# Gated block with spatial gating, forgetting attention and a SwiGLU feed-forward

A Trainium2 kernel in Tile, and a series of changes to it. Each change is traced through the code, then its result is given.

The kernel streams the large weight matrices through `raw` tiles and splits each into a rounded high part and a remainder, so that `mm3` forms a product from three float32r matmuls. It projects the normalised input, runs spatial gating and eight heads of causal forgetting attention, merges them through `w_o`, and ends with the gate, up and down projections. TensorE accumulates in eight `bank` tiles of PSUM, ScalarE and VectorE evacuate and split, GpSimd does side work in SBUF, and most DMAs go through `nc.sync`. Intermediates live in 60 shared `slot` buffers of 2 KiB, with larger activations and, at the end, the last four split down weights in four `big` buffers, and the other streamed weights in four buffers each of `raw`, `whi` and `wlo`. Data dependencies between tiles and the release of buffers order the engines, and three early preparation steps are pinned to program order.

## The reference

~~~python
import jax, jax.numpy as jnp
from jax import lax
import numpy as np
D_MODEL = 1024
BATCH = 1
SEQ = 512
DEPTH = 1
CHUNK = 128
N_SGU_GROUPS = 8
SGU_WIDTH = D_MODEL
SGU_GROUP_DIM = SGU_WIDTH // N_SGU_GROUPS
N_HEADS = 8
HEAD_DIM = 128
ATTN_WIDTH = N_HEADS * HEAD_DIM
Q_BLOCK = 128
D_FF = -(-8 * D_MODEL // (3 * 256)) * 256
EPS = 1e-6
_IN_SIZES = (SGU_WIDTH, SGU_WIDTH, ATTN_WIDTH, ATTN_WIDTH, ATTN_WIDTH, D_MODEL, D_MODEL, N_HEADS)
IN_WIDTH = sum(_IN_SIZES)
IN_SPLITS = tuple(int(s) for s in np.cumsum(_IN_SIZES)[:-1])
kernel_name = "hybrid_gmlp_fox_gated_block"
def rmsnorm(x, g):
    xf = x.astype(jnp.float32)
    r = lax.rsqrt(jnp.mean(xf * xf, axis=-1, keepdims=True) + EPS)
    return (xf * r * g.astype(jnp.float32)).astype(x.dtype)
def layernorm(x, g):
    xf = x.astype(jnp.float32)
    mu = jnp.mean(xf, axis=-1, keepdims=True)
    xc = xf - mu
    r = lax.rsqrt(jnp.mean(xc * xc, axis=-1, keepdims=True) + EPS)
    return (xc * r * g.astype(jnp.float32)).astype(x.dtype)
def spatial_gating(u, v, w_s, b_s, g_v):
    bsz, seq = v.shape[0], v.shape[1]
    v = layernorm(v, g_v)
    vc = v.reshape(bsz, seq // CHUNK, CHUNK, N_SGU_GROUPS, SGU_GROUP_DIM)
    causal = jnp.tril(jnp.ones((CHUNK, CHUNK), dtype=bool))
    w = jnp.where(causal[None], w_s, jnp.zeros_like(w_s))
    mixed = jnp.einsum('gts,bcsgd->bctgd', w, vc) + b_s.T[None, None, :, :, None]
    return u * mixed.reshape(bsz, seq, SGU_WIDTH)
def forgetting_attention(q, k, v, f_logit, b_f):
    bsz, seq = q.shape[0], q.shape[1]
    def heads(t):
        return t.reshape(bsz, seq, N_HEADS, HEAD_DIM).transpose(0, 2, 1, 3)
    q = heads(q) * (HEAD_DIM ** -0.5)
    k = heads(k)
    v = heads(v)
    log_f = jax.nn.log_sigmoid((f_logit + b_f).astype(jnp.float32))
    c = jnp.cumsum(log_f, axis=1).transpose(0, 2, 1)
    k_pos = jnp.arange(seq)
    def block(i):
        start = i * Q_BLOCK
        qi = lax.dynamic_slice_in_dim(q, start, Q_BLOCK, axis=2)
        ci = lax.dynamic_slice_in_dim(c, start, Q_BLOCK, axis=2)
        s = jnp.einsum('bhqd,bhkd->bhqk', qi, k).astype(jnp.float32)
        s = s + ci[..., None] - c[:, :, None, :]
        q_pos = start + jnp.arange(Q_BLOCK)
        s = jnp.where(k_pos[None, :] <= q_pos[:, None], s, -jnp.inf)
        p = jax.nn.softmax(s, axis=-1).astype(v.dtype)
        return jnp.einsum('bhqk,bhkd->bhqd', p, v)
    out = lax.map(block, jnp.arange(seq // Q_BLOCK))
    return out.transpose(1, 0, 3, 2, 4).reshape(bsz, seq, ATTN_WIDTH)
def swiglu(h, w_gate, w_up, w_down):
    return (jax.nn.silu(h @ w_gate) * (h @ w_up)) @ w_down
def setup_inputs(seed: int = 0) -> dict:
    key = jax.random.key(seed)
    ks = jax.random.split(key, 15)
    f32 = jnp.float32
    def nrm(k, shape, scale):
        return jax.random.normal(k, shape, f32) * scale
    def gain(k, shape):
        return 1.0 + 0.1 * jax.random.normal(k, shape, f32)
    x = jax.random.normal(ks[0], (BATCH, SEQ, D_MODEL), f32)
    mix_pre_g = gain(ks[1], (DEPTH, D_MODEL))
    w_in = nrm(ks[2], (DEPTH, D_MODEL, IN_WIDTH), D_MODEL ** -0.5)
    b_forget = jnp.linspace(1.0, 6.0, N_HEADS, dtype=f32)[None, :] + 0.1 * jax.random.normal(ks[3], (DEPTH, N_HEADS), f32)
    sgu_norm_g = gain(ks[4], (DEPTH, SGU_WIDTH))
    w_spatial = nrm(ks[5], (DEPTH, N_SGU_GROUPS, CHUNK, CHUNK), CHUNK ** -0.5)
    b_spatial = 1.0 + 0.1 * jax.random.normal(ks[6], (DEPTH, N_SGU_GROUPS, CHUNK), f32)
    w_out = nrm(ks[7], (DEPTH, D_MODEL, D_MODEL), D_MODEL ** -0.5)
    mix_post_g = gain(ks[8], (DEPTH, D_MODEL))
    ffn_pre_g = gain(ks[9], (DEPTH, D_MODEL))
    w_gate = nrm(ks[10], (DEPTH, D_MODEL, D_FF), D_MODEL ** -0.5)
    w_up = nrm(ks[11], (DEPTH, D_MODEL, D_FF), D_MODEL ** -0.5)
    w_down = nrm(ks[12], (DEPTH, D_FF, D_MODEL), D_FF ** -0.5)
    ffn_post_g = gain(ks[13], (DEPTH, D_MODEL))
    return {"x": x, "mix_pre_g": mix_pre_g, "w_in": w_in, "b_forget": b_forget,
            "sgu_norm_g": sgu_norm_g, "w_spatial": w_spatial, "b_spatial": b_spatial,
            "w_out": w_out, "mix_post_g": mix_post_g, "ffn_pre_g": ffn_pre_g,
            "w_gate": w_gate, "w_up": w_up, "w_down": w_down, "ffn_post_g": ffn_post_g}
def reference(x, mix_pre_g, w_in, b_forget, sgu_norm_g, w_spatial, b_spatial, w_out,
              mix_post_g, ffn_pre_g, w_gate, w_up, w_down, ffn_post_g):
    for l in range(DEPTH):
        h = rmsnorm(x, mix_pre_g[l])
        proj = h @ w_in[l]
        u, v_s, q, k, v_a, g_a, g_b, f_logit = jnp.split(proj, IN_SPLITS, axis=-1)
        y_a = spatial_gating(jax.nn.gelu(u), jax.nn.gelu(v_s), w_spatial[l], b_spatial[l], sgu_norm_g[l])
        y_b = forgetting_attention(q, k, v_a, f_logit, b_forget[l])
        merged = jax.nn.sigmoid(g_a) * y_a + jax.nn.sigmoid(g_b) * y_b
        x = x + rmsnorm(merged @ w_out[l], mix_post_g[l])
        h = rmsnorm(x, ffn_pre_g[l])
        x = x + rmsnorm(swiglu(h, w_gate[l], w_up[l], w_down[l]), ffn_post_g[l])
    return x
_drawn_inputs = setup_inputs
def setup_inputs(seed=0):
    import zlib
    import numpy as np
    out = dict(_drawn_inputs(seed))
    spreads = {}
    factors = {}
    for name, (base, spread) in spreads.items():
        noise = np.random.default_rng([zlib.crc32(name.encode()), seed]).standard_normal(out[name].shape)
        drawn = base * np.exp(spread * noise) if base else spread * noise
        out[name] = __import__('jax').numpy.asarray(drawn.astype(out[name].dtype))
    for name, factor in factors.items():
        out[name] = (out[name] * factor).astype(out[name].dtype)
    return out
~~~

## The kernel

This version passes the check below.

~~~python
from contextlib import ExitStack
import concourse.bass as bass
import concourse.tile as tile
from concourse import mybir
from concourse._compat import with_exitstack
from concourse.masks import make_identity
F32 = mybir.dt.float32
F32R = mybir.dt.float32r
I32 = mybir.dt.int32
AF = mybir.ActivationFunctionType
ALU = mybir.AluOpType
PSUM = bass.MemoryType.PSUM
DRAM = bass.MemoryType.DRAM
P = 128
S = 512
D = 1024
KC = D // P
NT = S // P
H = 8
FF = 2816
NF = FF // P
HALF = 512
EPS = 1e-6
QSCALE = P ** -0.5
BIG = 1e30
@with_exitstack
def trunk(ctx: ExitStack, tc: tile.TileContext, x, xt, w_n, w_f, w_u, w_ga, w_gb, w_qk,
          w_o, w_gu, w_d, pcol, b_f, w_sp, rows, out):
    nc = tc.nc
    sb = ctx.enter_context(tc.tile_pool(name="sb", bufs=1))
    st = ctx.enter_context(tc.tile_pool(name="st", bufs=1))
    sm = ctx.enter_context(tc.tile_pool(name="sm", bufs=4))
    ps = ctx.enter_context(tc.tile_pool(name="ps", bufs=8, space=PSUM))
    dr = ctx.enter_context(tc.tile_pool(name="dr", bufs=1, space=DRAM))
    NSLOT = 60
    def slot(name, dt=F32, cols=HALF):
        return sb.tile([P, cols], dt, tag="slot", bufs=NSLOT, name=name)
    def big(name):
        return sb.tile([P, 4, HALF], F32R, tag="big", bufs=4, name=name)
    def bank(name):
        return ps.tile([P, HALF], F32, tag="bank", name=name)
    def small(name, n=1):
        return sm.tile([P, n], F32, tag=f"sm{n}", bufs=32, name=name)
    mode = {"pin": False}
    def split(hi, lo, src, scale=None, eng=nc.vector):
        def keep(ins):
            if mode["pin"]:
                tc.keep_in_program_order(ins)
        if scale is None:
            keep(nc.scalar.activation(out=hi, in_=src, func=AF.Copy))
            keep(eng.tensor_tensor(out=lo, in0=src, in1=hi.bitcast(F32), op=ALU.subtract))
        else:
            keep(nc.scalar.activation(out=hi, in_=src, func=AF.Copy, scale=scale))
            keep(nc.vector.scalar_tensor_tensor(
                out=lo, in0=src, scalar=scale, in1=hi.bitcast(F32), op0=ALU.mult, op1=ALU.subtract))
    stream = []
    for kc in range(KC):
        stream.append(("vs", kc, w_n[0, kc]))
    for kc in range(KC):
        stream.append(("va", kc, w_n[1, kc]))
    for j in range(KC):
        stream.append(("u", j, w_u[j]))
    for j in range(KC):
        stream.append(("ga", j, w_ga[j]))
    for j in range(KC - 2):
        stream.append(("gb", j, w_gb[j]))
    for h in range(H):
        stream.append(("q", h, w_qk[h, 0]))
        stream.append(("k", h, w_qk[h, 1]))
        if h < 2:
            stream.append(("gb", KC - 2 + h, w_gb[KC - 2 + h]))
    for pr in range(2):
        for kc in range(KC):
            stream.append((f"o{pr}", kc, w_o[kc]))
    NPRE = 4
    for f in list(range(NF)) + list(range(NPRE)):
        t = "2" if sum(1 for s in stream if s[:2] == ("g", f)) else ""
        stream.append(("g" + t, f, w_gu[f, 0]))
        stream.append(("p" + t, f, w_gu[f, 1]))
    for kc in range(NF):
        stream.append(("d", kc, w_d[kc]))
    index = {(a, b): i for i, (a, b, _) in enumerate(stream)}
    ready = {}
    raws = {}
    state = {"next": 0, "load": 0}
    AHEAD = 3
    NRAW = 4
    RES = 4
    def fetch():
        i = state["load"]
        if i >= len(stream):
            return
        state["load"] = i + 1
        kind, n, src = stream[i]
        raw = st.tile([P, D], F32, tag="raw", bufs=NRAW, name=f"raw_{kind}{n}")
        if i == 0:
            for k in range(2):
                nc.sync.dma_start(out=raw[:, k * HALF:(k + 1) * HALF], in_=src[:, k * HALF:(k + 1) * HALF])
        else:
            nc.sync.dma_start(out=raw, in_=src)
        raws[i] = raw
    def prep_one():
        i = state["next"]
        if i >= len(stream):
            return
        if state["load"] <= i:
            fetch()
        state["next"] = i + 1
        kind, n, src = stream[i]
        raw = raws.pop(i)
        if kind == "d" and n >= NF - RES:
            t = big(f"wd{n}").rearrange("p a b -> p (a b)")
            hi, lo = t[:, :D], t[:, D:]
        else:
            hi = st.tile([P, D], F32R, tag="whi", bufs=4, name=f"whi_{kind}{n}")
            lo = st.tile([P, D], F32R, tag="wlo", bufs=4, name=f"wlo_{kind}{n}")
        small_steps = i == 0 or kind[0] in "qko" or (kind in "gp" and n <= NPRE)
        for k in range(2 if small_steps else 1):
            c = slice(k * HALF, (k + 1) * HALF) if small_steps else slice(0, D)
            pool = kind[0] in "ogp" and small_steps and i % 2 == 1
            split(hi[:, c], lo[:, c], raw[:, c], eng=nc.gpsimd if pool else nc.vector)
        ready[i] = (hi, lo)
        while state["load"] < min(i + 1 + NRAW, len(stream)):
            fetch()
    def unit(kind, n, pump=True):
        i = index[(kind, n)]
        ahead = 1 if kind in "qk" else AHEAD
        while pump and state["next"] <= min(i + ahead, len(stream) - 1):
            prep_one()
        return ready[i]
    def mm3(ps_ap, lh, ll, rh, rl, first, last):
        nc.tensor.matmul(ps_ap, lh, rh, start=first, stop=False)
        nc.tensor.matmul(ps_ap, lh, rl, start=False, stop=False)
        nc.tensor.matmul(ps_ap, ll, rh, start=False, stop=last)
    def rsqrt(e, a, b, name, n=1):
        v, y, w, t = (small(f"{k}_{name}", n) for k in "vywt")
        if n == 1:
            e.tensor_scalar(out=v, in0=a, scalar1=b, scalar2=D * EPS, op0=ALU.add, op1=ALU.add)
        else:
            e.tensor_tensor(out=v, in0=a, in1=b, op=ALU.add)
            e.tensor_scalar(out=v, in0=v, scalar1=D * EPS, scalar2=None, op0=ALU.add)
        e.tensor_scalar(out=y.bitcast(I32), in0=v.bitcast(I32), scalar1=-0.5,
                        scalar2=float(0x5F3759DF + (5 << 23)), op0=ALU.mult, op1=ALU.add)
        e.tensor_scalar(out=w, in0=v, scalar1=-0.5 / D, scalar2=None, op0=ALU.mult)
        for _ in range(3):
            if n == 1:
                e.tensor_scalar(out=t, in0=y, scalar1=y, scalar2=w, op0=ALU.mult, op1=ALU.mult)
                e.tensor_scalar(out=y, in0=t, scalar1=1.5, scalar2=y, op0=ALU.add, op1=ALU.mult)
            else:
                e.tensor_tensor(out=t, in0=y, in1=y, op=ALU.mult)
                e.tensor_tensor(out=t, in0=t, in1=w, op=ALU.mult)
                e.tensor_scalar(out=t, in0=t, scalar1=1.5, scalar2=None, op0=ALU.add)
                e.tensor_tensor(out=y, in0=y, in1=t, op=ALU.mult)
        return y
    pc = sb.tile([P, 2 * KC], F32, name="pc")
    nc.sync.dma_start(out=pc, in_=pcol)
    g_mix = pc[:, 0:KC]
    g_v = pc[:, KC:2 * KC]
    xts, xgh, xgl = [], [], []
    def load_xt(kc):
        t = slot(f"xt{kc}")
        nc.sync.dma_start(out=t, in_=xt[kc * P:(kc + 1) * P, :])
        xts.append(t)
    cold = sb.tile([P, 2 * P], F32, name="cold")
    nc.vector.memset(cold, 0.0)
    first = small("first")
    nc.scalar.activation(out=first, in_=cold[:, :1], func=AF.Copy)
    cb_ = bank("cold")
    for _ in range(4):
        nc.tensor.matmul(cb_[:, :2 * P], cold[:, :P], cold, start=True, stop=True)
    for kc in range(4):
        load_xt(kc)
        fetch()
    for kc in range(4, KC):
        load_xt(kc)
    ident = sb.tile([P, P], F32, name="ident")
    make_identity(nc, ident)
    maskd = sb.tile([P, P], F32, name="maskd")
    nc.gpsimd.memset(maskd, 0.0)
    nc.gpsimd.affine_select(out=maskd, in_=maskd, compare_op=ALU.is_ge, fill=BIG, base=0,
                            pattern=[[-1, P]], channel_multiplier=1)
    bfc = sb.tile([H, 1], F32, name="bfc")
    LO = 32
    wf = sb.tile([P, KC, H], F32, name="wf")
    wf2 = sb.tile([P, KC, LO + H], F32R, name="wf2")
    nc.gpsimd.memset(wf2.bitcast(F32), 0.0)
    wsp, bsb = [], []
    def row(i, name):
        ts_ = []
        for k in range(2):
            t = slot(f"{name}{k}")
            nc.sync.dma_start(out=t, in_=rows[i:i + 1, k * HALF:(k + 1) * HALF].to_broadcast([P, HALF]))
            ts_.append(t)
        return ts_
    def load_spatial():
        for i in range(2):
            t = slot(f"wsp{i}").rearrange("p (g t) -> p g t", g=4)
            nc.sync.dma_start(out=t, in_=w_sp[:, 4 * i:4 * i + 4, :])
            nc.gpsimd.affine_select(out=t, in_=t, compare_op=ALU.is_ge, fill=0.0, base=0,
                                    pattern=[[0, 4], [1, P]], channel_multiplier=-1)
            wsp.append(t)
        bsb.extend(t.rearrange("p (g t) -> p g t", g=4) for t in row(0, "bsb"))
        nc.sync.dma_start(out=bfc, in_=b_f)
        nc.sync.dma_start(out=wf, in_=w_f)
        split(wf2[:, :, :H], wf2[:, :, LO:], wf)
    def xg(kc):
        h_, l_ = slot(f"xgh{kc}", F32R), slot(f"xgl{kc}", F32R)
        split(h_, l_, xts[kc], scale=g_mix[:, kc:kc + 1])
        xgh.append(h_)
        xgl.append(l_)
    def natural(kind, banks, lhs, hook, after, tail=2):
        def part(kc, tb, w, halves=(0, 1)):
            lh, ll = lhs(kc, tb)
            for i in halves:
                c = slice(i * HALF, (i + 1) * HALF)
                mm3(banks[tb][i], lh, ll, w[0][:, c], w[1][:, c], kc == 0, kc == KC - 1)
        for kc in range(KC - tail):
            w = unit(kind, kc)
            hook(kc)
            if kind == "vs" and kc == 0:
                for i in range(2):
                    for tb in range(NT):
                        part(kc, tb, w, (i,))
                continue
            for tb in range(NT):
                part(kc, tb, w)
        ws = []
        for kc in range(KC - tail, KC):
            ws.append(unit(kind, kc, kc == KC - tail))
            hook(kc)
        for tb in range(NT):
            for kc in range(KC - tail, KC):
                part(kc, tb, ws[kc - KC + tail])
            after(tb)
    def lhs_x(kc, tb):
        c = slice(tb * P, (tb + 1) * P)
        return xgh[kc][:, c], xgl[kc][:, c]
    ss2 = sb.tile([P, 2 * NT], F32, name="ss2")
    rx = sb.tile([P, NT], F32, name="rx")
    rdr = dr.tile([S], F32, name="rdr")
    rb = slot("rb")
    xr = {}
    def load_x(tb):
        for i in range(2):
            t = slot(f"xr{tb}{i}")
            nc.sync.dma_start(out=t, in_=x[tb * P:(tb + 1) * P, i * HALF:(i + 1) * HALF])
            xr[tb, i] = t
    def sum_x(tb):
        for i in range(2):
            t = xr.pop((tb, i))
            nc.vector.tensor_tensor_reduce(
                out=t, in0=t, in1=t, scale=1.0, scalar=0.0, op0=ALU.mult, op1=ALU.add,
                accum_out=ss2[:, 2 * tb + i:2 * tb + i + 1])
    def rms_x():
        s2v = ss2.rearrange("p (t i) -> p t i", i=2)
        nc.gpsimd.tensor_copy(out=rx, in_=rsqrt(nc.gpsimd, s2v[:, :, 0], s2v[:, :, 1], "x", NT))
        with nc.allow_non_contiguous_dma(reason="512 numbers"):
            nc.sync.dma_start(out=rdr.rearrange("(t p) -> p t", p=P), in_=rx)
        nc.sync.dma_start(out=rb, in_=rdr.rearrange("(o s) -> o s", o=1).to_broadcast([P, S]))
    def hook_vs(kc):
        if kc + 3 < KC:
            xg(kc + 3)
        if kc == 1:
            for tb in range(NT):
                load_x(tb)
        if 3 <= kc < 7:
            sum_x(kc - 3)
        if kc == 7:
            rms_x()
    vhat = [[slot(f"vh{tb}{i}") for i in range(2)] for tb in range(NT)]
    bst = sb.tile([P, NT, 2, 6], F32, name="bst")
    mv = sb.tile([P, NT, 2], F32, name="mv")
    def gelu_vs(tb):
        for i in range(2):
            nc.scalar.activation(out=vhat[tb][i], in_=bk[tb][i], func=AF.Gelu_apprx_tanh,
                                 scale=rx[:, tb:tb + 1])
            nc.vector.bn_stats(out=bst[:, tb, i, :], in_=vhat[tb][i])
        nc.vector.bn_aggr(out=mv[:, tb, :], in_=bst[:, tb, :, :])
    def norm_vs():
        vv = small("vv", NT)
        nc.gpsimd.tensor_scalar(out=vv, in0=mv[:, :, 1], scalar1=float(D), scalar2=None, op0=ALU.mult)
        zz = small("zz", NT)
        nc.gpsimd.memset(zz, 0.0)
        rv = rsqrt(nc.gpsimd, vv, zz, "v", NT)
        for tb in range(NT):
            for i in range(2):
                nc.vector.tensor_scalar(out=vhat[tb][i], in0=vhat[tb][i], scalar1=mv[:, tb, 0:1],
                                        scalar2=rv[:, tb:tb + 1], op0=ALU.subtract, op1=ALU.mult)
    bk = [[bank(f"vs{tb}{i}") for i in range(2)] for tb in range(NT)]
    mode["pin"] = True
    for kc in range(3):
        xg(kc)
        prep_one()
    mode["pin"] = False
    natural("vs", bk, lhs_x, hook_vs, gelu_vs)
    hth = [big(f"hth{i}") for i in range(2)]
    htl = [big(f"htl{i}") for i in range(2)]
    def hook_va(kc):
        if kc == 1:
            norm_vs()
        if kc == 2:
            load_spatial()
        t = slot(f"ht{kc}")
        nc.vector.scalar_tensor_tensor(out=t, in0=xts[kc], scalar=g_mix[:, kc:kc + 1], in1=rb,
                                       op0=ALU.mult, op1=ALU.mult)
        split(hth[kc // 4][:, kc % 4, :], htl[kc // 4][:, kc % 4, :], t)
    vah, val = [], []
    def split_va(tb):
        for i in range(2):
            h_, l_ = slot(f"vah{tb}{i}", F32R), slot(f"val{tb}{i}", F32R)
            split(h_, l_, bk[tb][i], scale=rx[:, tb:tb + 1])
            vah.append(h_)
            val.append(l_)
    bk = [[bank(f"va{tb}{i}") for i in range(2)] for tb in range(NT)]
    natural("va", bk, lhs_x, hook_va, split_va)
    def feat(kind, n):
        wh, wl = unit(kind, n)
        b = bank(f"{kind}{n}")
        for kc in range(KC):
            c = slice(kc * P, (kc + 1) * P)
            mm3(b, wh[:, c], wl[:, c], hth[kc // 4][:, kc % 4, :], htl[kc // 4][:, kc % 4, :],
                kc == 0, kc == KC - 1)
        return b
    fb = bank("f")
    for kc in range(KC):
        h_, l_ = (t[kc // 4][:, kc % 4, :] for t in (hth, htl))
        if kc == 0:
            nc.tensor.matmul(fb[:LO + H, :], wf2[:, kc, :], h_, start=True, stop=False)
        nc.tensor.matmul(fb[:H, :], wf2[:, kc, :H], l_, start=False, stop=False)
        if kc > 0:
            nc.tensor.matmul(fb[:LO + H, :], wf2[:, kc, :], h_, start=False, stop=kc == KC - 1)
    z, zl = slot("z")[:H, :], slot("zl")[:H, :]
    nc.scalar.activation(out=z, in_=fb[:H, :], func=AF.Identity, bias=bfc)
    nc.scalar.activation(out=zl, in_=fb[LO:LO + H, :], func=AF.Copy)
    nc.vector.tensor_tensor(out=z, in0=z, in1=zl, op=ALU.add)
    za = slot("za")[:H, :]
    nc.scalar.activation(out=za, in_=z, func=AF.Abs)
    nc.scalar.activation(out=za, in_=za, func=AF.Exp, scale=-1.0)
    nc.scalar.activation(out=za, in_=za, func=AF.Ln, bias=1.0)
    nc.vector.scalar_tensor_tensor(out=z, in0=z, scalar=0.0, in1=za, op0=ALU.min, op1=ALU.subtract)
    cs, ones8 = slot("cs")[:H, :], slot("ones8")[:H, :]
    nc.gpsimd.memset(ones8, 1.0)
    nc.vector.tensor_tensor_scan(out=cs, data0=ones8, data1=z, initial=0.0, op0=ALU.mult, op1=ALU.add)
    cdr = dr.tile([H, S], F32, name="cdr")
    nc.scalar.dma_start(out=cdr, in_=cs)
    cq = sb.tile([P, NT, H], F32, name="cq")
    def columns_c():
        cqb = bank("cq")
        for tb in range(NT):
            nc.tensor.transpose(out=cqb[:, tb * H:(tb + 1) * H], in_=cs[:, tb * P:(tb + 1) * P],
                                identity=ident[:H, :H])
        nc.vector.tensor_copy(out=cq, in_=cqb[:, :NT * H])
    ug = []
    for j in range(KC):
        b = feat("u", j)
        t = slot(f"ug{j}")
        nc.scalar.activation(out=t, in_=b, func=AF.Gelu_apprx_tanh)
        if j == 2:
            columns_c()
        ug.append(t)
    ya = []
    for j in range(KC):
        b = feat("ga", j)
        sg = slot(f"sga{j}")
        nc.scalar.activation(out=sg, in_=b, func=AF.Sigmoid)
        mb = bank(f"mix{j}")
        for tb in range(NT):
            nc.tensor.matmul(mb[:, tb * P:(tb + 1) * P],
                             vhat[tb][j // 4][:, (j % 4) * P:(j % 4 + 1) * P], wsp[j // 4][:, j % 4, :],
                             start=True, stop=True)
        y = slot(f"ya{j}")
        nc.vector.scalar_tensor_tensor(
            out=y.rearrange("p (c t) -> p c t", c=NT), in0=mb.rearrange("p (c t) -> p c t", c=NT),
            scalar=g_v[:, j:j + 1], in1=bsb[j // 4][:, j % 4:j % 4 + 1, :].to_broadcast([P, NT, P]),
            op0=ALU.mult, op1=ALU.add)
        nc.gpsimd.tensor_tensor(out=sg, in0=sg, in1=ug[j], op=ALU.mult)
        nc.vector.tensor_tensor(out=y, in0=y, in1=sg, op=ALU.mult)
        ya.append(y)
    sgb = []
    def gate_b(j):
        b = feat("gb", j)
        t = slot(f"sgb{j}")
        nc.scalar.activation(out=t, in_=b, func=AF.Sigmoid)
        sgb.append(t)
    for j in range(KC - 2):
        gate_b(j)
    mgh, mgl = [None] * H, [None] * H
    qk, pend_b, pend_s, pend_t = {}, {}, {}, {}
    def proj_q(h):
        b = feat("q", h)
        h_, l_ = slot(f"qh{h}", F32R), slot(f"ql{h}", F32R)
        nc.scalar.activation(out=h_, in_=b, func=AF.Copy, scale=QSCALE)
        nc.vector.scalar_tensor_tensor(out=l_, in0=b, scalar=QSCALE, in1=h_.bitcast(F32),
                                       op0=ALU.mult, op1=ALU.subtract)
        qk[h] = [h_, l_]
    def proj_k(h):
        b = feat("k", h)
        h_, l_ = slot(f"kh{h}", F32R), slot(f"kl{h}", F32R)
        split(h_, l_, b)
        qk[h] += [h_, l_]
    def bias(h):
        cb = slot(f"cb{h}")
        nc.sync.dma_start(out=cb, in_=cdr[h:h + 1, :].to_broadcast([P, S]))
        pend_b[h] = []
        for i in range(NT):
            n = (i + 1) * P
            dm = slot(f"dm{h}{i}")
            nc.gpsimd.tensor_scalar(out=dm[:, :n], in0=cb[:, :n], scalar1=cq[:, i, h:h + 1],
                                    scalar2=None, op0=ALU.subtract)
            nc.gpsimd.tensor_tensor(out=dm[:, i * P:n], in0=dm[:, i * P:n], in1=maskd, op=ALU.add)
            pend_b[h].append(dm)
    def scores(h):
        qh, ql, kh, kl = qk.pop(h)
        dms = pend_b.pop(h)
        mx, nm, rs, ri = (small(f"{a}{h}", NT) for a in ("mx", "nm", "rs", "ri"))
        sp, pr = [], []
        for i in range(NT):
            n = (i + 1) * P
            dm = dms[i]
            b = bank(f"s{h}{i}")
            m = max(n, 2 * P)
            q_ = slice(i * P, n)
            mm3(b[:, :m], qh[:, q_], ql[:, q_], kh[:, :m], kl[:, :m], True, True)
            nc.vector.tensor_tensor_reduce(out=dm[:, :n], in0=b[:, :n], in1=dm[:, :n], scale=1.0,
                                           scalar=-3e38, op0=ALU.subtract, op1=ALU.max,
                                           accum_out=mx[:, i:i + 1])
            nc.vector.tensor_scalar_mul(nm[:, i:i + 1], mx[:, i:i + 1], -1.0)
            sp.append(dm)
        for i in range(NT):
            n = (i + 1) * P
            nc.scalar.activation(out=sp[i][:, :n], in_=sp[i][:, :n], func=AF.Exp, bias=nm[:, i:i + 1],
                                 accum_out=rs[:, i:i + 1])
        nc.vector.reciprocal(out=ri, in_=rs)
        for i in range(NT):
            n = (i + 1) * P
            nc.vector.tensor_scalar_mul(sp[i][:, :n], sp[i][:, :n], ri[:, i:i + 1])
        pend_s[h] = sp
    def transposes(h):
        sp = pend_s.pop(h)
        pt = []
        for kb in range(NT):
            b = bank(f"pt{h}{kb}")
            for i in range(kb, NT):
                nc.tensor.transpose(out=b[:, (i - kb) * P:(i - kb + 1) * P],
                                    in_=sp[i][:, kb * P:(kb + 1) * P], identity=ident)
            n = (NT - kb) * P
            h_, l_ = slot(f"pth{h}{kb}", F32R), slot(f"ptl{h}{kb}", F32R)
            if kb == NT - 1:
                nc.gpsimd.memset(h_[:, 0:P].bitcast(F32), 0.0)
                nc.gpsimd.memset(l_[:, 0:P].bitcast(F32), 0.0)
                split(h_[:, P:2 * P], l_[:, P:2 * P], b[:, :n])
            else:
                split(h_[:, :n], l_[:, :n], b[:, :n])
            pt.append((h_, l_))
        pend_t[h] = pt
    def values(h):
        pt = pend_t.pop(h)
        b = bank(f"y{h}")
        for kb in range(NT):
            k0 = min(kb, NT - 2) * P
            n = S - k0
            v_ = slice((h % 4) * P, (h % 4 + 1) * P)
            vh, vl = vah[2 * kb + h // 4][:, v_], val[2 * kb + h // 4][:, v_]
            mm3(b[:, k0:], vh, vl, pt[kb][0][:, :n], pt[kb][1][:, :n], kb == 0, kb == NT - 1)
        nc.vector.tensor_tensor(out=sgb[h], in0=b, in1=sgb[h], op=ALU.mult)
    def merge(h):
        nc.gpsimd.tensor_tensor(out=sgb[h], in0=sgb[h], in1=ya[h], op=ALU.add)
        mgh[h], mgl[h] = slot(f"mgh{h}", F32R), slot(f"mgl{h}", F32R)
        split(mgh[h], mgl[h], sgb[h])
    bias(0)
    for h in range(H):
        proj_q(h)
        proj_k(h)
        if h >= 2:
            values(h - 2)
        else:
            gate_b(KC - 2 + h)
        if h >= 1:
            transposes(h - 1)
        scores(h)
        if h + 1 < H:
            bias(h + 1)
        if h >= 2:
            merge(h - 2)
    def lhs_m(kc, tb):
        c = slice(tb * P, (tb + 1) * P)
        return mgh[kc][:, c], mgl[kc][:, c]
    def out_part(kc, tb, w, banks):
        lh, ll = lhs_m(kc, tb)
        for i in range(2):
            c = slice(i * HALF, (i + 1) * HALF)
            mm3(banks[tb][i], lh, ll, w[0][:, c], w[1][:, c], kc == 0, kc == KC - 1)
    def out_pass(pr_, banks, between, after):
        tbs = (2 * pr_, 2 * pr_ + 1)
        for tb in tbs:
            banks[tb] = [bank(f"o{tb}{i}") for i in range(2)]
        for kc in range(KC - 2):
            w = unit(f"o{pr_}", kc)
            for tb in tbs:
                out_part(kc, tb, w, banks)
            between(kc)
        ws = [unit(f"o{pr_}", KC - 2), unit(f"o{pr_}", KC - 1, False)]
        for tb in tbs:
            for kc in (KC - 2, KC - 1):
                out_part(kc, tb, ws[kc - KC + 2], banks)
            after(tb)
    x2 = [[None, None] for _ in range(NT)]
    h2h = [big(f"h2h{i}") for i in range(2)]
    h2l = [big(f"h2l{i}") for i in range(2)]
    g_post, g_pre = row(1, "g_post"), row(2, "g_pre")
    x2n = {}
    def finish_out(tb):
        banks = ob
        ss = small(f"so{tb}", 2)
        xr = []
        for i in range(2):
            t = slot(f"xr2{tb}{i}")
            nc.sync.dma_start(out=t, in_=x[tb * P:(tb + 1) * P, i * HALF:(i + 1) * HALF])
            xr.append(t)
        ts_ = []
        for i in range(2):
            c = slice(i * HALF, (i + 1) * HALF)
            j = slot(f"sq{tb}{i}")
            nc.scalar.activation(out=j, in_=banks[tb][i], func=AF.Square, accum_out=ss[:, i:i + 1])
            t = slot(f"og{tb}{i}")
            nc.vector.tensor_tensor(out=t, in0=banks[tb][i], in1=g_post[i], op=ALU.mult)
            ts_.append(t)
        r = rsqrt(nc.vector, ss[:, 0:1], ss[:, 1:2], f"o{tb}")
        ss = small(f"sx{tb}", 2)
        for i in range(2):
            nc.vector.scalar_tensor_tensor(out=xr[i], in0=ts_[i], scalar=r, in1=xr[i],
                                           op0=ALU.mult, op1=ALU.add)
            x2[tb][i] = xr[i]
            nc.scalar.activation(out=ts_[i], in_=xr[i], func=AF.Square, accum_out=ss[:, i:i + 1])
        r = rsqrt(nc.vector, ss[:, 0:1], ss[:, 1:2], f"x{tb}")
        for i in range(2):
            nc.vector.scalar_tensor_tensor(out=ts_[i], in0=xr[i], scalar=r, in1=g_pre[i],
                                           op0=ALU.mult, op1=ALU.mult)
        x2n[tb] = ts_
    def turn(tb):
        for i in range(2):
            b = bank(f"ht{tb}{i}")
            for k in range(4):
                nc.tensor.transpose(out=b[:, k * P:(k + 1) * P], in_=x2n[tb][i][:, k * P:(k + 1) * P],
                                    identity=ident)
            o = slice(tb * P, (tb + 1) * P)
            bv = b.rearrange("p (k t) -> p k t", k=4)
            split(h2h[i][:, :, o], h2l[i][:, :, o], bv)
    def between0(kc):
        if kc == 0:
            values(H - 2)
            merge(H - 2)
        if kc == 2:
            transposes(H - 1)
        if kc == 4:
            values(H - 1)
            merge(H - 1)
    def between1(kc):
        if kc in (0, 1):
            finish_out(kc)
        if kc == 4:
            turn(0)
    ob = [None] * NT
    out_pass(0, ob, between0, lambda tb: None)
    def after1(tb):
        if tb == NT - 2:
            turn(1)
        else:
            prep_one()
            prep_one()
        finish_out(tb)
    out_pass(1, ob, between1, after1)
    ath, atl = [None] * NF, [None] * NF
    def ffn(f, c, again):
        t = "2" if again else ""
        n = c.stop - c.start
        bs = []
        for kind in ("g", "p"):
            if f == NPRE - 1 and not again:
                turn(2 if kind == "g" else 3)
            wh, wl = unit(kind + t, f)
            b = bank(f"{kind}{t}{f}")
            for kc in range(KC):
                w_ = slice(kc * P, (kc + 1) * P)
                mm3(b[:, :n], wh[:, w_], wl[:, w_], h2h[kc // 4][:, kc % 4, c], h2l[kc // 4][:, kc % 4, c],
                    kc == 0, kc == KC - 1)
            bs.append(b)
        if ath[f] is None:
            ath[f], atl[f] = slot(f"ath{f}", F32R), slot(f"atl{f}", F32R)
        s_ = slot(f"si{f}{t}")
        nc.scalar.activation(out=s_[:, :n], in_=bs[0][:, :n], func=AF.Silu)
        nc.vector.tensor_tensor(out=s_[:, :n], in0=bs[1][:, :n], in1=s_[:, :n], op=ALU.mult)
        split(ath[f][:, c], atl[f][:, c], s_[:, :n])
    for f in range(NF):
        ffn(f, slice(0, 2 * P) if f < NPRE else slice(0, S), False)
    for f in range(NPRE):
        ffn(f, slice(2 * P, S), True)
    g_fpost = row(3, "g_fpost")
    db = [[bank(f"d{tb}{i}") for i in range(2)] for tb in range(NT)]
    def down(kc, tb, i, w):
        o = slice(tb * P, (tb + 1) * P)
        c = slice(i * HALF, (i + 1) * HALF)
        mm3(db[tb][i], ath[kc][:, o], atl[kc][:, o], w[0][:, c], w[1][:, c], kc == 0, kc == NF - 1)
    for kc in range(NF - RES):
        w = unit("d", kc)
        for tb in range(NT):
            for i in range(2):
                down(kc, tb, i, w)
    last = [unit("d", kc) for kc in range(NF - RES, NF)]
    for tb in range(NT):
        end = tb == NT - 1
        ss = small(f"sd{tb}", 2)
        ts_ = [slot(f"dg{tb}{i}") for i in range(2)]
        for i in range(2):
            for kc in range(NF - RES, NF):
                down(kc, tb, i, last[kc - NF + RES])
            j = slot(f"dsq{tb}{i}")
            nc.scalar.activation(out=j, in_=db[tb][i], func=AF.Square, accum_out=ss[:, i:i + 1])
            nc.vector.tensor_tensor(out=ts_[i], in0=db[tb][i], in1=g_fpost[i], op=ALU.mult)
        e = nc.vector if end else nc.gpsimd
        r = rsqrt(e, ss[:, 0:1], ss[:, 1:2], f"d{tb}")
        step = HALF // 2 if end else HALF
        for i in range(2):
            for c0 in range(0, HALF, step):
                c = slice(c0, c0 + step)
                nc.vector.scalar_tensor_tensor(out=ts_[i][:, c], in0=ts_[i][:, c], scalar=r,
                                               in1=x2[tb][i][:, c], op0=ALU.mult, op1=ALU.add)
                q = nc.scalar if end and c0 else nc.sync
                q.dma_start(out=out[tb * P:(tb + 1) * P, i * HALF + c0:i * HALF + c0 + step],
                            in_=ts_[i][:, c])
def kernel(**inputs):
    import concourse.bacc as bacc
    import numpy as np
    from concourse.bass_utils import run_bass_kernel_spmd
    a = {k: np.asarray(v) for k, v in inputs.items()}
    x = a["x"].reshape(S, D)
    w = a["w_in"][0]
    def cols(m):
        n = m.shape[1] // P
        return m.reshape(KC, P, n, P).transpose(2, 1, 0, 3).reshape(n, P, KC * P)
    part = lambda i: w[:, i * D:(i + 1) * D]
    arrays = {
        "x": x,
        "xt": x.T,
        "w_n": np.stack([part(1).reshape(KC, P, D), part(4).reshape(KC, P, D)]),
        "w_f": w[:, 7 * D:].reshape(KC, P, H).transpose(1, 0, 2),
        "w_u": cols(part(0)),
        "w_ga": cols(part(5)),
        "w_gb": cols(part(6)),
        "w_qk": np.stack([cols(part(2)), cols(part(3))], axis=1),
        "w_o": a["w_out"][0].reshape(KC, P, D),
        "w_gu": np.stack([cols(a["w_gate"][0]), cols(a["w_up"][0])], axis=1),
        "w_d": a["w_down"][0].reshape(NF, P, D),
        "pcol": np.concatenate([a["mix_pre_g"][0].reshape(KC, P).T, a["sgu_norm_g"][0].reshape(KC, P).T], axis=1),
        "b_f": a["b_forget"].reshape(H, 1),
        "w_sp": a["w_spatial"][0].transpose(2, 0, 1),
        "rows": np.stack([a["b_spatial"][0].reshape(D), a["mix_post_g"][0], a["ffn_pre_g"][0], a["ffn_post_g"][0]]),
    }
    arrays = {k: np.ascontiguousarray(v) for k, v in arrays.items()}
    nc = bacc.Bacc("TRN2", target_bir_lowering=False, num_devices=1)
    args = [nc.dram_tensor(f"in_{k}", v.shape, mybir.dt.from_np(v.dtype), kind="ExternalInput").ap()
            for k, v in arrays.items()]
    out = nc.dram_tensor("out_y", (S, D), F32, kind="ExternalOutput").ap()
    with tile.TileContext(nc) as tc:
        trunk(tc, *args, out)
    r = run_bass_kernel_spmd(nc, [{f"in_{k}": v for k, v in arrays.items()}], core_ids=[0])
    return r.results[0]["out_y"].reshape(1, S, D)
~~~

## The check

Each version is built for the chip and then run in the instruction-level simulator with its race detector on. The run must end, and the outputs must be finite and agree with the reference within bounds. A version can fail by a data race (a PSUM bank conflict among them), a semaphore race, a deadlock, NaN or inf, wrong values, a read of memory that it has not written, or a refusal by the build. The simulator fills memory that was never written with NaN and refuses most reads of bytes that still belong to an earlier tile. Tile gives a tile its slot at its first write; tiles of one tag take their slots in the order in which the code first writes them, while other ready work may be reordered; a deadlock over slots is found when the kernel is built.

## Change 1, to the kernel above

~~~diff
--- before.py
+++ after.py
@@ -558,14 +558,12 @@
     def between1(kc):
         if kc in (0, 1):
             finish_out(kc)
-        if kc == 4:
-            turn(0)
+        if kc in (4, 5):
+            turn(kc - 4)
     ob = [None] * NT
     out_pass(0, ob, between0, lambda tb: None)
     def after1(tb):
-        if tb == NT - 2:
-            turn(1)
-        else:
+        if tb == NT - 1:
             prep_one()
             prep_one()
         finish_out(tb)
@@ -608,26 +606,21 @@
                 down(kc, tb, i, w)
     last = [unit("d", kc) for kc in range(NF - RES, NF)]
     for tb in range(NT):
-        end = tb == NT - 1
         ss = small(f"sd{tb}", 2)
-        ts_ = [slot(f"dg{tb}{i}") for i in range(2)]
+        ts_ = []
         for i in range(2):
             for kc in range(NF - RES, NF):
                 down(kc, tb, i, last[kc - NF + RES])
             j = slot(f"dsq{tb}{i}")
             nc.scalar.activation(out=j, in_=db[tb][i], func=AF.Square, accum_out=ss[:, i:i + 1])
-            nc.vector.tensor_tensor(out=ts_[i], in0=db[tb][i], in1=g_fpost[i], op=ALU.mult)
-        e = nc.vector if end else nc.gpsimd
-        r = rsqrt(e, ss[:, 0:1], ss[:, 1:2], f"d{tb}")
-        step = HALF // 2 if end else HALF
-        for i in range(2):
-            for c0 in range(0, HALF, step):
-                c = slice(c0, c0 + step)
-                nc.vector.scalar_tensor_tensor(out=ts_[i][:, c], in0=ts_[i][:, c], scalar=r,
-                                               in1=x2[tb][i][:, c], op0=ALU.mult, op1=ALU.add)
-                q = nc.scalar if end and c0 else nc.sync
-                q.dma_start(out=out[tb * P:(tb + 1) * P, i * HALF + c0:i * HALF + c0 + step],
-                            in_=ts_[i][:, c])
+            t = slot(f"dg{tb}{i}")
+            nc.vector.tensor_tensor(out=t, in0=db[tb][i], in1=g_fpost[i], op=ALU.mult)
+            ts_.append(t)
+        r = rsqrt(nc.vector if tb == NT - 1 else nc.gpsimd, ss[:, 0:1], ss[:, 1:2], f"d{tb}")
+        for i in range(2):
+            nc.vector.scalar_tensor_tensor(out=ts_[i], in0=ts_[i], scalar=r, in1=x2[tb][i],
+                                           op0=ALU.mult, op1=ALU.add)
+            nc.sync.dma_start(out=out[tb * P:(tb + 1) * P, i * HALF:(i + 1) * HALF], in_=ts_[i])
 def kernel(**inputs):
     import concourse.bacc as bacc
     import numpy as np
~~~

The change moves `turn(1)` from `after1` into `between1` at `kc == 5`, and rewrites the final loop with later `dg` tile calls and unsplit stores on `nc.sync`. Two things are to be checked: whether `turn(1)` can obtain its banks and finished `x2n[1]` at its new place, and whether each `dg` tile gets a slot and is complete before its store.

`turn(1)` reads `x2n[1]`, which `finish_out(1)` sets in `between1(1)`, four `kc` steps earlier. Of the eight `bank` buffers, the second pass holds four for token blocks 2 and 3. The other four belong to `ob[0]` and `ob[1]`, whose last readers are in `finish_out(0)` and `finish_out(1)`. Both stand earlier and need no later bank, so each `turn` gets its two. `turn(1)` writes columns 128 to 255 of `h2h` and `h2l` before `ffn` reads them. `after1` still calls `prep_one` twice, at `tb == 3` only.

A slot is given at first write, so the order stays `dsq`, `dg`, `dsq`, `dg` per token block. `ath` and `atl` hold at most 44 slots, `x2` 8 and `g_fpost` 2, which leaves at least 6 of 60. A `dsq` is free after its `Square`, a `dg` after its own store. Each `dg` is written over 512 columns, updated in place over 512 and then read by the DMA, so data dependencies order the three. Eight stores cover four row blocks by two halves.

Verdict: it passes the check.

Result: the version passed the check.

## Change 2, to the kernel above

~~~diff
--- before.py
+++ after.py
@@ -62,13 +62,11 @@
         stream.append(("u", j, w_u[j]))
     for j in range(KC):
         stream.append(("ga", j, w_ga[j]))
-    for j in range(KC - 2):
+    for j in range(KC):
         stream.append(("gb", j, w_gb[j]))
     for h in range(H):
         stream.append(("q", h, w_qk[h, 0]))
         stream.append(("k", h, w_qk[h, 1]))
-        if h < 2:
-            stream.append(("gb", KC - 2 + h, w_gb[KC - 2 + h]))
     for pr in range(2):
         for kc in range(KC):
             stream.append((f"o{pr}", kc, w_o[kc]))
@@ -93,9 +91,10 @@
         state["load"] = i + 1
         kind, n, src = stream[i]
         raw = st.tile([P, D], F32, tag="raw", bufs=NRAW, name=f"raw_{kind}{n}")
-        if i == 0:
-            for k in range(2):
-                nc.sync.dma_start(out=raw[:, k * HALF:(k + 1) * HALF], in_=src[:, k * HALF:(k + 1) * HALF])
+        if kind == "f":
+            nc.gpsimd.memset(raw, 0.0)
+            with nc.allow_non_contiguous_dma(reason="eight columns a row"):
+                nc.sync.dma_start(out=raw.rearrange("p (k m) -> p k m", k=KC)[:, :, :H], in_=w_f)
         else:
             nc.sync.dma_start(out=raw, in_=src)
         raws[i] = raw
@@ -114,7 +113,8 @@
         else:
             hi = st.tile([P, D], F32R, tag="whi", bufs=4, name=f"whi_{kind}{n}")
             lo = st.tile([P, D], F32R, tag="wlo", bufs=4, name=f"wlo_{kind}{n}")
-        small_steps = i == 0 or kind[0] in "qko" or (kind in "gp" and n <= NPRE)
+        small_steps = kind[0] in "qko" or (kind in "gp" and n <= NPRE)
+        done = []
         for k in range(2 if small_steps else 1):
             c = slice(k * HALF, (k + 1) * HALF) if small_steps else slice(0, D)
             pool = kind[0] in "ogp" and small_steps and i % 2 == 1
~~~

The change puts all eight `gb` weights before the `q`/`k` pairs in `stream`, adds an `"f"` branch to `fetch`, and loads and splits the first weight whole. Two things are to be checked: whether `whi` and `wlo` keep `gb` 6 and 7 until `gate_b` reads them without blocking later preparation, and whether the first `raw` is fully loaded before its single `split`.

In `stream`, `gb` 0 to 7 now stand at indices 32 to 39, `q0` at 40, `k0` at 41 and `q1` at 42. `gate_b(5)` uses `AHEAD = 3` and prepares up to 40, so the four `whi` and `wlo` pairs hold `gb` 5, 6, 7 and `q0`. `proj_q(0)` looks one ahead and prepares `k0` in the pair that `gate_b(5)` has read. `proj_k(0)` prepares `q1` in the pair of `q0`. `gate_b(6)` finds `state["next"]` at 43 and prepares nothing, and its matmuls free `gb6`. `k1` and `q2` again find pairs already read while `gb7` waits for `gate_b(7)`. Every pair asked for has its readers earlier in the code, so no circle forms.

No entry of `stream` has kind `"f"`, so the first `raw` takes the plain branch: one DMA over 1,024 columns. `small_steps` is false for index 0, so one activation and one subtract read the same 1,024 columns. Both overlap the DMA's write and wait for its completion; the subtract also waits for `hi`.

Verdict: it passes the check.

Result: the version passed the check.

## Change 3, on top of change 1

~~~diff
--- before.py
+++ after.py
@@ -558,8 +558,8 @@
     def between1(kc):
         if kc in (0, 1):
             finish_out(kc)
-        if kc in (4, 5):
-            turn(kc - 4)
+        if kc == 4:
+            turn(0)
     ob = [None] * NT
     out_pass(0, ob, between0, lambda tb: None)
     def after1(tb):
~~~

The change makes `between1` call only `turn(0)`, at `kc == 4`, and leaves the shortened `after1` as it is. Two things are to be checked: whether every column block of `h2h` and `h2l` that `ffn` reads is written by a `turn` call beforehand, and whether each `x2n` entry's slots are released in time for later `slot` tiles.

`turn(tb)` is the only writer of `h2h` and `h2l`, and each call writes the 128 columns from `tb * P`. `between1` now calls `turn(0)`, `after1` holds no `turn`, and `ffn` calls `turn(2)` and `turn(3)` at `f == NPRE - 1`. No line calls `turn(1)`, so columns 128 to 255 are never written. `ffn(0, slice(0, 2 * P), False)` reads columns 0 to 255: the first product of its first `mm3` takes `h2h[0][:, 0, c]`.

The tag `big` has four buffers, which `hth0`, `hth1`, `htl0` and `htl1` held until `feat("k", 7)`. `htl0` loses its last reader first, at the second product of `mm3` with `kc == 3`, and `h2h0` is the first new `big` tile written. The unwritten columns of `h2h0` still belong to the earlier tile, so the read is illegal. On a chip, stale numbers would enter output rows 128 to 255.

`x2n[1]` merely loses its reader. Its two `og` slots are released after `finish_out(1)`, so later `slot` tiles are not held up.

Verdict: it reads memory that it has not written, or goes out of bounds.

Result: the version read memory that it had not written, or went out of bounds.

~~~text
RuntimeError: Attempt to read data for sbuf tensor h2h0_3094 (id: 486) accessed memory that's potentially conflicting with
  - htl0_496 (line 39, id: 99)
~~~

## Change 4, to the kernel above

~~~diff
--- before.py
+++ after.py
@@ -304,9 +304,14 @@
         nc.vector.scalar_tensor_tensor(out=t, in0=xts[kc], scalar=g_mix[:, kc:kc + 1], in1=rb,
                                        op0=ALU.mult, op1=ALU.mult)
         split(hth[kc // 4][:, kc % 4, :], htl[kc // 4][:, kc % 4, :], t)
-    vah, val = [], []
+    vah, val, vaf = [], [], []
     def split_va(tb):
         for i in range(2):
+            if tb == NT - 1:
+                t = slot(f"vaf{i}")
+                nc.scalar.activation(out=t, in_=bk[tb][i], func=AF.Copy, scale=rx[:, tb:tb + 1])
+                vaf.append(t)
+                continue
             h_, l_ = slot(f"vah{tb}{i}", F32R), slot(f"val{tb}{i}", F32R)
             split(h_, l_, bk[tb][i], scale=rx[:, tb:tb + 1])
             vah.append(h_)
@@ -392,11 +397,14 @@
         nc.scalar.activation(out=h_, in_=b, func=AF.Copy, scale=QSCALE)
         nc.vector.scalar_tensor_tensor(out=l_, in0=b, scalar=QSCALE, in1=h_.bitcast(F32),
                                        op0=ALU.mult, op1=ALU.subtract)
-        qk[h] = [h_, l_]
+        f_ = slot(f"qk{h}", F32, 2 * P)
+        nc.scalar.activation(out=f_[:, :P], in_=b[:, :P], func=AF.Copy, scale=QSCALE)
+        qk[h] = [f_, h_, l_]
     def proj_k(h):
         b = feat("k", h)
         h_, l_ = slot(f"kh{h}", F32R), slot(f"kl{h}", F32R)
         split(h_, l_, b)
+        nc.scalar.activation(out=qk[h][0][:, P:], in_=b[:, :P], func=AF.Copy)
         qk[h] += [h_, l_]
     def bias(h):
         cb = slot(f"cb{h}")
@@ -410,7 +418,7 @@
             nc.gpsimd.tensor_tensor(out=dm[:, i * P:n], in0=dm[:, i * P:n], in1=maskd, op=ALU.add)
             pend_b[h].append(dm)
     def scores(h):
-        qh, ql, kh, kl = qk.pop(h)
+        f_, qh, ql, kh, kl = qk.pop(h)
         dms = pend_b.pop(h)
         mx, nm, rs, ri = (small(f"{a}{h}", NT) for a in ("mx", "nm", "rs", "ri"))
         sp, pr = [], []
@@ -418,9 +426,11 @@
             n = (i + 1) * P
             dm = dms[i]
             b = bank(f"s{h}{i}")
-            m = max(n, 2 * P)
             q_ = slice(i * P, n)
-            mm3(b[:, :m], qh[:, q_], ql[:, q_], kh[:, :m], kl[:, :m], True, True)
+            if i == 0:
+                nc.tensor.matmul(b[:, :n], f_[:, :P], f_[:, P:], start=True, stop=True)
+            else:
+                mm3(b[:, :n], qh[:, q_], ql[:, q_], kh[:, :n], kl[:, :n], True, True)
             nc.vector.tensor_tensor_reduce(out=dm[:, :n], in0=b[:, :n], in1=dm[:, :n], scale=1.0,
                                            scalar=-3e38, op0=ALU.subtract, op1=ALU.max,
                                            accum_out=mx[:, i:i + 1])
@@ -444,24 +454,24 @@
                 nc.tensor.transpose(out=b[:, (i - kb) * P:(i - kb + 1) * P],
                                     in_=sp[i][:, kb * P:(kb + 1) * P], identity=ident)
             n = (NT - kb) * P
-            h_, l_ = slot(f"pth{h}{kb}", F32R), slot(f"ptl{h}{kb}", F32R)
             if kb == NT - 1:
-                nc.gpsimd.memset(h_[:, 0:P].bitcast(F32), 0.0)
-                nc.gpsimd.memset(l_[:, 0:P].bitcast(F32), 0.0)
-                split(h_[:, P:2 * P], l_[:, P:2 * P], b[:, :n])
+                f_ = slot(f"pt{h}", F32, P)
+                nc.scalar.activation(out=f_, in_=b[:, :n], func=AF.Copy)
+                pt.append(f_)
             else:
+                h_, l_ = slot(f"pth{h}{kb}", F32R), slot(f"ptl{h}{kb}", F32R)
                 split(h_[:, :n], l_[:, :n], b[:, :n])
-            pt.append((h_, l_))
+                pt.append((h_, l_))
         pend_t[h] = pt
     def values(h):
         pt = pend_t.pop(h)
         b = bank(f"y{h}")
-        for kb in range(NT):
-            k0 = min(kb, NT - 2) * P
-            n = S - k0
-            v_ = slice((h % 4) * P, (h % 4 + 1) * P)
+        v_ = slice((h % 4) * P, (h % 4 + 1) * P)
+        for kb in range(NT - 1):
             vh, vl = vah[2 * kb + h // 4][:, v_], val[2 * kb + h // 4][:, v_]
-            mm3(b[:, k0:], vh, vl, pt[kb][0][:, :n], pt[kb][1][:, :n], kb == 0, kb == NT - 1)
+            n = S - kb * P
+            mm3(b[:, kb * P:], vh, vl, pt[kb][0][:, :n], pt[kb][1][:, :n], kb == 0, False)
+        nc.tensor.matmul(b[:, S - P:], vaf[h // 4][:, v_], pt[NT - 1], start=False, stop=True)
         nc.vector.tensor_tensor(out=sgb[h], in0=b, in1=sgb[h], op=ALU.mult)
     def merge(h):
         nc.gpsimd.tensor_tensor(out=sgb[h], in0=sgb[h], in1=ya[h], op=ALU.add)
@@ -616,11 +626,15 @@
                 down(kc, tb, i, last[kc - NF + RES])
             j = slot(f"dsq{tb}{i}")
             nc.scalar.activation(out=j, in_=db[tb][i], func=AF.Square, accum_out=ss[:, i:i + 1])
-            nc.vector.tensor_tensor(out=ts_[i], in0=db[tb][i], in1=g_fpost[i], op=ALU.mult)
+            if end and i:
+                nc.scalar.activation(out=ts_[i], in_=db[tb][i], func=AF.Copy)
+                nc.gpsimd.tensor_tensor(out=ts_[i], in0=ts_[i], in1=g_fpost[i], op=ALU.mult)
+            else:
+                nc.vector.tensor_tensor(out=ts_[i], in0=db[tb][i], in1=g_fpost[i], op=ALU.mult)
         e = nc.vector if end else nc.gpsimd
         r = rsqrt(e, ss[:, 0:1], ss[:, 1:2], f"d{tb}")
-        step = HALF // 2 if end else HALF
-        for i in range(2):
+        for i in range(2):
+            step = HALF // 2 if end and i else HALF
             for c0 in range(0, HALF, step):
                 c = slice(c0, c0 + step)
                 nc.vector.scalar_tensor_tensor(out=ts_[i][:, c], in0=ts_[i][:, c], scalar=r,
~~~

The change uses single float32 matmuls for the first score block and last value block, writes the remaining score products with `n` in place of `m`, and moves one final multiply to GpSimd after a ScalarE copy. Two things are to be checked: whether the added `qk{h}` tiles obtain and release slots without a circular wait, and whether the closing `vaf` matmul in `values` accumulates onto the earlier partial sums in `b`.

`proj_q` writes `qh`, `ql` and the first half of the new `qk{h}`, `proj_k` writes `kh`, `kl` and the other half, and `scores(h)` is the last reader of all five. Just before `values(h - 2)` the live tiles are 16 of `ya`, `sgb`, `mgh` and `mgl` together, 14 of `vah`, `val` and `vaf`, 4 `dm` of head `h` and 4 of head `h - 1`, 7 transposed tiles of head `h - 2`, one `cb` and these five. That is 51 of 60, and each release depends only on earlier code, so no circle forms. Score blocks 1 to 3 already had `m` equal to `n`.

In `values` the `mm3` with `kb == 0` starts all 512 columns of `b`; `kb` 1 and 2 add from columns 128 and 256. The `vaf` matmul has `start=False` on columns 384 to 511. The Trainium skill's page "PSUM — Partial Sum Buffer" states that such a matmul adds where an earlier one set the bits, and all three did.

The GpSimd multiply reads `ts_[1]` and `g_fpost[1]`, both in SBUF.

Verdict: it passes the check.

Result: the version passed the check.

## Change 5, on top of change 4

This one passes the check and is taken as given; a later change starts from it.

~~~diff
--- before.py
+++ after.py
@@ -626,15 +626,11 @@
                 down(kc, tb, i, last[kc - NF + RES])
             j = slot(f"dsq{tb}{i}")
             nc.scalar.activation(out=j, in_=db[tb][i], func=AF.Square, accum_out=ss[:, i:i + 1])
-            if end and i:
-                nc.scalar.activation(out=ts_[i], in_=db[tb][i], func=AF.Copy)
-                nc.gpsimd.tensor_tensor(out=ts_[i], in0=ts_[i], in1=g_fpost[i], op=ALU.mult)
-            else:
-                nc.vector.tensor_tensor(out=ts_[i], in0=db[tb][i], in1=g_fpost[i], op=ALU.mult)
+            nc.vector.tensor_tensor(out=ts_[i], in0=db[tb][i], in1=g_fpost[i], op=ALU.mult)
         e = nc.vector if end else nc.gpsimd
         r = rsqrt(e, ss[:, 0:1], ss[:, 1:2], f"d{tb}")
-        for i in range(2):
-            step = HALF // 2 if end and i else HALF
+        step = HALF // 2 if end else HALF
+        for i in range(2):
             for c0 in range(0, HALF, step):
                 c = slice(c0, c0 + step)
                 nc.vector.scalar_tensor_tensor(out=ts_[i][:, c], in0=ts_[i][:, c], scalar=r,
~~~

## Change 6, on top of change 4

~~~diff
--- before.py
+++ after.py
@@ -62,13 +62,11 @@
         stream.append(("u", j, w_u[j]))
     for j in range(KC):
         stream.append(("ga", j, w_ga[j]))
-    for j in range(KC - 2):
+    for j in range(KC):
         stream.append(("gb", j, w_gb[j]))
     for h in range(H):
         stream.append(("q", h, w_qk[h, 0]))
         stream.append(("k", h, w_qk[h, 1]))
-        if h < 2:
-            stream.append(("gb", KC - 2 + h, w_gb[KC - 2 + h]))
     for pr in range(2):
         for kc in range(KC):
             stream.append((f"o{pr}", kc, w_o[kc]))
@@ -93,9 +91,10 @@
         state["load"] = i + 1
         kind, n, src = stream[i]
         raw = st.tile([P, D], F32, tag="raw", bufs=NRAW, name=f"raw_{kind}{n}")
-        if i == 0:
-            for k in range(2):
-                nc.sync.dma_start(out=raw[:, k * HALF:(k + 1) * HALF], in_=src[:, k * HALF:(k + 1) * HALF])
+        if kind == "f":
+            nc.gpsimd.memset(raw, 0.0)
+            with nc.allow_non_contiguous_dma(reason="eight columns a row"):
+                nc.sync.dma_start(out=raw.rearrange("p (k m) -> p k m", k=KC)[:, :, :H], in_=w_f)
         else:
             nc.sync.dma_start(out=raw, in_=src)
         raws[i] = raw
~~~

The change places all eight `gb` weights ahead of the `q`/`k` pairs in `stream`, adds an `"f"` branch to `fetch`, and loads the first weight with one DMA. Two things are to be checked: whether the four `whi` and `wlo` buffers can hold `gb` 6 and 7 until `gate_b` without a circular wait, and whether both half splits of the first weight follow its whole `raw` load.

`unit` looks up a weight by `index[(kind, n)]`, so `gate_b(6)` and `gate_b(7)` find indices 38 and 39 while `q0` is 40. `gate_b(5)` at 37 prepares through 40, which fills the four `whi` and `wlo` pairs with `gb5`, `gb6`, `gb7` and `q0`. `kind in "qk"` limits `proj_q(0)` to one ahead: `k0` takes the pair of `gb5`, whose matmuls precede it. `proj_k(0)` then places `q1` where `proj_q(0)` has read `q0`. Two pairs stay with `gb6` and `gb7`, and two serve the queries and keys. `gate_b(6)` prepares nothing, because `state["next"]` is already 43, and it frees a third pair. `k1` and `q2` need only read-out pairs, so `gate_b(7)` is reached without a circular wait.

The `"f"` branch is never entered, since no entry of `stream` has that kind. The first `raw` gets one DMA over columns 0 to 1,023. `small_steps` still holds for `i == 0`, so two splits read columns 0 to 511 and 512 to 1,023. Each range overlaps the DMA's write, so all four split instructions wait for its completion.

Verdict: it passes the check.

Result: the version passed the check.

## Change 7, on top of change 5

~~~diff
--- before.py
+++ after.py
@@ -626,11 +626,12 @@
                 down(kc, tb, i, last[kc - NF + RES])
             j = slot(f"dsq{tb}{i}")
             nc.scalar.activation(out=j, in_=db[tb][i], func=AF.Square, accum_out=ss[:, i:i + 1])
-            nc.vector.tensor_tensor(out=ts_[i], in0=db[tb][i], in1=g_fpost[i], op=ALU.mult)
+            g = nc.gpsimd if end and i else nc.vector
+            g.tensor_tensor(out=ts_[i], in0=db[tb][i], in1=g_fpost[i], op=ALU.mult)
         e = nc.vector if end else nc.gpsimd
         r = rsqrt(e, ss[:, 0:1], ss[:, 1:2], f"d{tb}")
-        step = HALF // 2 if end else HALF
-        for i in range(2):
+        for i in range(2):
+            step = HALF // 2 if end and i else HALF
             for c0 in range(0, HALF, step):
                 c = slice(c0, c0 + step)
                 nc.vector.scalar_tensor_tensor(out=ts_[i][:, c], in0=ts_[i][:, c], scalar=r,
~~~

The change issues the last `g_fpost` multiply through `g`, which is GpSimd for the second half of the last token block, and splits only that half's update and store. Two things are to be checked: whether the engine chosen as `g` can access every operand of its `tensor_tensor`, and whether the per-half `step` slices cover all 512 columns of each `ts_[i]`.

`g` is `nc.gpsimd` when `end and i`, that is for `tb == 3` and `i == 1`, one of the eight multiplies. The instruction has three operands. `ts_[1]` and `g_fpost[1]` are `slot` tiles of pool `sb`, so they lie in SBUF. `in0=db[3][1]` is the tile `bank("d31")` of pool `ps`, which is opened with `space=PSUM`. The Trainium skill's page "PSUM — Partial Sum Buffer" states that GpSimd can neither read nor write PSUM and that the compiler's verifier rejects such an operand. The engine is named in the call, so no ordering or wait can help. In the version it starts from, `nc.vector` issued this multiply, and VectorE has a path to the bank. The build must refuse the `g.tensor_tensor` at `d31`.

The `step` slices are sound. For `tb == 3` the first half uses one slice of 512 columns, and the second uses two of 256 at `c0` 0 and 256; other token blocks use 512 throughout. That code for the last block stands after the illegal multiply, which is met first.

Verdict: the build refuses it.

Result: the version was refused by the build.

~~~text
ValueError: I-6244 (InstTensorTensor): ins[0], tensor 'd31_5527', is in PSUM, which the Pool engine (nc.gpsimd) cannot read or write, and the compiler refuses it. Issue this instruction on nc.vector or nc.scalar, or give it a tensor in SBUF
  line 676, in kernel: trunk(tc, *args, out)
  line 630, in trunk: g.tensor_tensor(out=ts_[i], in0=db[tb][i], in1=g_fpost[i], op=ALU.mult)
~~~
